# Recurrent phase rebalanced between VectorE and ScalarE: squares, key-input split, slot order and early query-input loads

A Trainium2 kernel in raw Bass, reviewed for correctness before it was run.

## The reference

~~~python
import jax, jax.numpy as jnp
from jax import lax
import numpy as np
D_MODEL = 1024
BATCH = 1
SEQ = 2048
DEPTH = 2
DEC_BATCH = 1
DEC_SEQ = 64
PAST_LEN = 2048
CHUNK = 64
N_A_LAYERS = DEPTH // 2
N_B_LAYERS = DEPTH - N_A_LAYERS
D_RNN = D_MODEL
GATE_BLOCK = 256
N_GATE_BLOCKS = D_RNN // GATE_BLOCK
CONV_W = 4
LRU_C = 8.0
HEAD_DIM = 64
N_HEADS = D_MODEL // HEAD_DIM
N_KV = 2
GROUP = N_HEADS // N_KV
WINDOW = 128
WIN_CHUNKS = WINDOW // CHUNK
EPS = 1e-6
NEG = -1e30
kernel_name = "yoco_rglru_swa_sink_stream_step"
def _rmsnorm(x, g):
    xf = x.astype(jnp.float32)
    y = xf * lax.rsqrt(jnp.mean(xf * xf, axis=-1, keepdims=True) + EPS)
    return (y * g.astype(jnp.float32)).astype(x.dtype)
def _causal_conv(u, buf, w, b):
    t = u.shape[1]
    up = jnp.concatenate([buf.astype(u.dtype), u], axis=1)
    out = b
    for j in range(CONV_W):
        out = out + w[j] * up[:, j:j + t]
    return out, up[:, -(CONV_W - 1):]
def _block_diag(u, w, b):
    bsz, t, _ = u.shape
    ub = u.reshape(bsz, t, N_GATE_BLOCKS, GATE_BLOCK)
    return jnp.einsum('btnc,ncd->btnd', ub, w).reshape(bsz, t, D_RNN) + b
def _rglru(u, h0, w_gx, b_gx, w_ga, b_ga, lam):
    uf = u.astype(jnp.float32)
    i_t = jax.nn.sigmoid(_block_diag(u, w_gx, b_gx).astype(jnp.float32))
    r_t = jax.nn.sigmoid(_block_diag(u, w_ga, b_ga).astype(jnp.float32))
    log_a = LRU_C * r_t * jax.nn.log_sigmoid(lam.astype(jnp.float32))
    a = jnp.exp(log_a)
    mult = jnp.sqrt(-jnp.expm1(2.0 * log_a))
    bx = mult * i_t * uf
    bx = bx.at[:, 0].add(a[:, 0] * h0.astype(jnp.float32))
    def combine(l, r):
        return (l[0] * r[0], r[0] * l[1] + r[1])
    _, h = lax.associative_scan(combine, (a, bx), axis=1)
    return h, h[:, -1]
def _layer_a(x, conv_buf, h0, norm_g, w_in, cw, cb, w_gx, b_gx, w_ga, b_ga, lam, w_out):
    u = _rmsnorm(x, norm_g) @ w_in
    xb, gate = jnp.split(u, 2, axis=-1)
    xc, new_buf = _causal_conv(xb, conv_buf, cw, cb)
    h, h_last = _rglru(xc, h0, w_gx, b_gx, w_ga, b_ga, lam)
    y = (h * jax.nn.silu(gate.astype(jnp.float32))).astype(x.dtype) @ w_out
    return x + y, new_buf.astype(conv_buf.dtype), h_last.astype(h0.dtype)
def _shared_kv(x, norm_g, w_kv, k_norm):
    bsz, t, _ = x.shape
    kv = _rmsnorm(x, norm_g) @ w_kv
    k, v = jnp.split(kv, 2, axis=-1)
    k = _rmsnorm(k.reshape(bsz, t, N_KV, HEAD_DIM), k_norm)
    v = v.reshape(bsz, t, N_KV, HEAD_DIM)
    return k, v
def _sink_attention(q, k, v, sink, valid):
    s = jnp.einsum('bnqhgd,bnkhd->bnhgqk', q.astype(jnp.float32), k.astype(jnp.float32))
    s = s * (HEAD_DIM ** -0.5)
    s = jnp.where(valid[None, :, None, None, None, :], s, NEG)
    sk = sink.astype(jnp.float32).reshape(1, 1, N_KV, GROUP, 1, 1)
    m = jnp.maximum(jnp.max(s, axis=-1, keepdims=True), sk)
    p = jnp.exp(s - m)
    denom = jnp.sum(p, axis=-1, keepdims=True) + jnp.exp(sk - m)
    return jnp.einsum('bnhgqk,bnkhd->bnqhgd', p / denom, v.astype(jnp.float32))
def _band_attend(q, k, v, sink):
    bsz, s = q.shape[:2]
    nc = s // CHUNK
    qc = q.reshape(bsz, nc, CHUNK, N_KV, GROUP, HEAD_DIM)
    pad = ((0, 0), (WINDOW, 0), (0, 0), (0, 0))
    kp = jnp.pad(k, pad).reshape(bsz, nc + WIN_CHUNKS, CHUNK, N_KV, HEAD_DIM)
    vp = jnp.pad(v, pad).reshape(bsz, nc + WIN_CHUNKS, CHUNK, N_KV, HEAD_DIM)
    kb = jnp.concatenate([kp[:, j:j + nc] for j in range(WIN_CHUNKS + 1)], axis=2)
    vb = jnp.concatenate([vp[:, j:j + nc] for j in range(WIN_CHUNKS + 1)], axis=2)
    key_pos = (jnp.arange(nc)[:, None] * CHUNK
               + jnp.arange((WIN_CHUNKS + 1) * CHUNK)[None, :] - WINDOW)
    o = _sink_attention(qc, kb, vb, sink, key_pos >= 0)
    return o.reshape(bsz, s, N_HEADS * HEAD_DIM)
def _step_attend(q, k_all, v_all, sink):
    bsz, t = q.shape[:2]
    qc = q.reshape(bsz, 1, t, N_KV, GROUP, HEAD_DIM)
    valid = jnp.ones((1, k_all.shape[1]), dtype=bool)
    o = _sink_attention(qc, k_all[:, None], v_all[:, None], sink, valid)
    return o.reshape(bsz, t, N_HEADS * HEAD_DIM)
def _layer_b(x, k_att, v_att, is_prompt, norm_g, w_in, q_norm, sink, w_out):
    bsz, t, _ = x.shape
    u = _rmsnorm(x, norm_g) @ w_in
    q, gate = jnp.split(u, 2, axis=-1)
    q = _rmsnorm(q.reshape(bsz, t, N_HEADS, HEAD_DIM), q_norm)
    if is_prompt:
        o = _band_attend(q, k_att, v_att, sink)
    else:
        o = _step_attend(q, k_att, v_att, sink)
    y = (o * jax.nn.silu(gate.astype(jnp.float32))).astype(x.dtype) @ w_out
    return x + y
def _trunk(x, conv_state, h_state, k_cache, v_cache, is_prompt, params):
    (norm_a, w_in_a, conv_w, conv_b, w_gate_x, b_gate_x, w_gate_a, b_gate_a, lru_lambda,
     w_out_a, norm_kv, w_kv, k_norm, norm_b, w_in_b, q_norm, sinks, w_out_b) = params
    new_conv, new_h = [], []
    k_att = v_att = k_buf = v_buf = None
    for layer in range(DEPTH):
        if layer < N_A_LAYERS:
            i = layer
            x, cbuf, hl = _layer_a(x, conv_state[i], h_state[i], norm_a[i], w_in_a[i], conv_w[i],
                                   conv_b[i], w_gate_x[i], b_gate_x[i], w_gate_a[i], b_gate_a[i],
                                   lru_lambda[i], w_out_a[i])
            new_conv.append(cbuf)
            new_h.append(hl)
        else:
            if layer == N_A_LAYERS:
                k_new, v_new = _shared_kv(x, norm_kv, w_kv, k_norm)
                if is_prompt:
                    k_att, v_att = k_new, v_new
                else:
                    k_att = jnp.concatenate([k_cache.astype(k_new.dtype), k_new], axis=1)
                    v_att = jnp.concatenate([v_cache.astype(v_new.dtype), v_new], axis=1)
                k_buf, v_buf = k_att[:, -WINDOW:], v_att[:, -WINDOW:]
            j = layer - N_A_LAYERS
            x = _layer_b(x, k_att, v_att, is_prompt, norm_b[j], w_in_b[j], q_norm[j], sinks[j],
                         w_out_b[j])
    return x, jnp.stack(new_conv), jnp.stack(new_h), k_buf, v_buf
def setup_inputs(seed: int = 0) -> dict:
    key = jax.random.key(seed)
    ks = jax.random.split(key, 32)
    f32 = jnp.float32
    nrm = lambda k, shape, scale: jax.random.normal(k, shape, f32) * scale
    u = jax.random.uniform(ks[14], (N_A_LAYERS, D_RNN), f32, 0.9, 0.999)
    return {
        "x_prompt": nrm(ks[0], (BATCH, SEQ, D_MODEL), 1.0),
        "x_sample": nrm(ks[1], (DEC_BATCH, DEC_SEQ, D_MODEL), 1.0),
        "state_conv": nrm(ks[2], (N_A_LAYERS, DEC_BATCH, CONV_W - 1, D_RNN), 1.0),
        "state_rglru": nrm(ks[3], (N_A_LAYERS, DEC_BATCH, D_RNN), 0.5),
        "cache_k_win": nrm(ks[4], (DEC_BATCH, WINDOW, N_KV, HEAD_DIM), 1.0),
        "cache_v_win": nrm(ks[5], (DEC_BATCH, WINDOW, N_KV, HEAD_DIM), 1.0),
        "norm_a": 1.0 + nrm(ks[6], (N_A_LAYERS, D_MODEL), 0.02),
        "w_in_a": nrm(ks[7], (N_A_LAYERS, D_MODEL, 2 * D_RNN), D_MODEL ** -0.5),
        "conv_w": nrm(ks[8], (N_A_LAYERS, CONV_W, D_RNN), CONV_W ** -0.5),
        "conv_b": nrm(ks[9], (N_A_LAYERS, D_RNN), 0.02),
        "w_gate_x": nrm(ks[10], (N_A_LAYERS, N_GATE_BLOCKS, GATE_BLOCK, GATE_BLOCK), GATE_BLOCK ** -0.5),
        "b_gate_x": nrm(ks[11], (N_A_LAYERS, D_RNN), 0.02),
        "w_gate_a": nrm(ks[12], (N_A_LAYERS, N_GATE_BLOCKS, GATE_BLOCK, GATE_BLOCK), GATE_BLOCK ** -0.5),
        "b_gate_a": nrm(ks[13], (N_A_LAYERS, D_RNN), 0.02),
        "lru_lambda": jnp.log(u) - jnp.log1p(-u),
        "w_out_a": nrm(ks[15], (N_A_LAYERS, D_RNN, D_MODEL), D_RNN ** -0.5),
        "norm_kv": 1.0 + nrm(ks[16], (D_MODEL,), 0.02),
        "w_kv": nrm(ks[17], (D_MODEL, 2 * N_KV * HEAD_DIM), D_MODEL ** -0.5),
        "k_norm": 1.0 + nrm(ks[18], (HEAD_DIM,), 0.02),
        "norm_b": 1.0 + nrm(ks[19], (N_B_LAYERS, D_MODEL), 0.02),
        "w_in_b": nrm(ks[20], (N_B_LAYERS, D_MODEL, 2 * N_HEADS * HEAD_DIM), D_MODEL ** -0.5),
        "q_norm": 1.0 + nrm(ks[21], (N_B_LAYERS, HEAD_DIM), 0.02),
        "sinks": nrm(ks[22], (N_B_LAYERS, N_HEADS), 0.5),
        "w_out_b": nrm(ks[23], (N_B_LAYERS, N_HEADS * HEAD_DIM, D_MODEL), (N_HEADS * HEAD_DIM) ** -0.5),
    }
def reference(x_prompt, x_sample, state_conv, state_rglru, cache_k_win, cache_v_win,
              norm_a, w_in_a, conv_w, conv_b, w_gate_x, b_gate_x, w_gate_a, b_gate_a, lru_lambda,
              w_out_a, norm_kv, w_kv, k_norm, norm_b, w_in_b, q_norm, sinks, w_out_b):
    params = (norm_a, w_in_a, conv_w, conv_b, w_gate_x, b_gate_x, w_gate_a, b_gate_a, lru_lambda,
              w_out_a, norm_kv, w_kv, k_norm, norm_b, w_in_b, q_norm, sinks, w_out_b)
    bp = x_prompt.shape[0]
    conv0 = jnp.zeros((N_A_LAYERS, bp, CONV_W - 1, D_RNN), x_prompt.dtype)
    h0 = jnp.zeros((N_A_LAYERS, bp, D_RNN), x_prompt.dtype)
    y_prompt, conv_p, h_p, k_p, v_p = _trunk(x_prompt, conv0, h0, None, None, True, params)
    y_sample, conv_s, h_s, k_s, v_s = _trunk(x_sample, state_conv, state_rglru, cache_k_win,
                                             cache_v_win, False, params)
    return (y_prompt, y_sample, conv_p, h_p, k_p, v_p, conv_s, h_s, k_s, v_s)
_drawn_inputs = setup_inputs
def setup_inputs(seed=0):
    import zlib
    import numpy as np
    out = dict(_drawn_inputs(seed))
    spreads = {}
    factors = {'b_gate_x': 7.186,
     'b_gate_a': 8.0,
     'norm_kv': 2.853,
     'k_norm': 2.835,
     'norm_b': 8.0,
     'q_norm': 8.0,
     'sinks': 8.0}
    for name, (base, spread) in spreads.items():
        noise = np.random.default_rng([zlib.crc32(name.encode()), seed]).standard_normal(out[name].shape)
        drawn = base * np.exp(spread * noise) if base else spread * noise
        out[name] = __import__('jax').numpy.asarray(drawn.astype(out[name].dtype))
    for name, factor in factors.items():
        out[name] = (out[name] * factor).astype(out[name].dtype)
    return out
~~~

## The kernel before

This version passed the check below.

Parts that the change does not touch are left out, as marked.

~~~python
from contextlib import ExitStack
import concourse.bass as bass
from concourse import mybir
from concourse.alu_op_type import AluOpType as ALU
F32 = mybir.dt.float32
F32R = mybir.dt.float32r
ACT = mybir.ActivationFunctionType
AX = mybir.AxisListType
P = 128
D = 1024
NB = D // P
SAMPLE = 64
PROMPT = 2048
TOTAL = SAMPLE + PROMPT
WINDOW = 128
CHUNK = 64
HEAD = 64
CONV = 4
HALO = CONV - 1
EPS = 1e-6
PT = 352
PN = TOTAL // PT
RT = 264
RN = TOTAL // RT
AT = 256
AN = PROMPT // AT
NG = 4
SLOTS_A, SLOTS_B, SLOTS_C = 8, 6, 2
UNITS_IN_A, UNITS_GATE, UNITS_KV, UNITS_OUT_A = 16, 4, 2, 8
U_A1 = 0
U_GATE = U_A1 + UNITS_IN_A
U_KV = U_GATE + UNITS_GATE
U_OUT_A = U_KV + UNITS_KV
U_B1 = U_OUT_A + UNITS_OUT_A
U_OUT_B = U_B1 + 16
UNITS = U_OUT_B + 8
# ... lines 37 to 54 left out
def build(nc, A):
    stack = ExitStack()
    with stack:
        def sem(name):
            return stack.enter_context(nc.semaphore(name))
        def sems(name, n):
            return [sem(f"{name}{i}") for i in range(n)]
        def tensors(where):
            def sb(name, shape, dt=F32):
                return where.enter_context(nc.sbuf_tensor(name, shape, dt))
# ... lines 65 to 85 left out
        banks = [stack.enter_context(nc.psum_tensor(f"bank{i}", [P, 512], F32)) for i in range(4, 8)]
        s_banks = stack.enter_context(nc.psum_tensor("s_banks", [P, 4, 512], F32))
        bank = [s_banks[:, i, :] for i in range(4)] + [b[:, :] for b in banks]
        N_CONST = 3
        G_A, G_KV, G_B, B_X, B_A, LAM, CB, H0, KN, QN = range(10)
        CW = 10
# ... lines 92 to 104 left out
        w_lo_b = msb("w_lo_b", [P, SLOTS_B, D], F32R)
        def slot(k, extra=None):
            if k < SLOTS_A:
                return w_hi_a[:, k, :], w_lo_a[:, k, :]
# ... lines 109 to 275 left out
        def nothing(s, j):
            pass
        def load_input(eng, m, s, blk):
            nx = m.x.shape[1]
            need(eng, m.x_lo, NB * s + blk + 1 - nx)
# ... lines 281 to 283 left out
        def high_input(eng, m, s, par, blk):
# ... lines 285 to 288 left out
            nc.scalar.activation(m.hi[par][:, blk, :], m.x[:, blk % nx, :], ACT.Copy,
                                 scale=vec[:, m.gain, blk:blk + 1]).then_inc(m.x_hi, 1)
            need(eng, m.sq_added, n)
            nc.scalar.activation(m.sq[:, 0, :], m.x[:, blk % nx, :], ACT.Square).then_inc(m.sq_done, 1)
        def low_input(eng, m, s, par, blk):
            nx, n = m.x.shape[1], NB * s + blk
            eng.wait_ge(m.x_hi, n + 1)
            nc.vector.scalar_tensor_tensor(out=m.lo[par][:, blk, :], in0=m.x[:, blk % nx, :],
                                           scalar=vec[:, m.gain, blk:blk + 1], in1=m.hi[par][:, blk, :].bitcast(F32),
                                           op0=ALU.mult, op1=ALU.subtract).then_inc(m.x_lo, 1)
            eng.wait_ge(m.sq_done, n + 1)
            if blk == 0:
                need(eng, m.ms_done, s)
                nc.vector.tensor_copy(m.acc[:, 0, :], m.sq[:, 0, :]).then_inc(m.sq_added, 1)
            else:
                eng.wait_ge(m.sq_added, n)
                nc.vector.tensor_tensor(m.acc[:, 0, :], m.acc[:, 0, :], m.sq[:, 0, :], ALU.add)\
                  .then_inc(m.sq_added, 1)
        def run_project(eng, m, body):
            if m.first_weights:
# ... lines 309 to 314 left out
        def project_sync(eng, m, starts):
            def body(s, par):
                for j in range(2 * NB):
# ... lines 318 to 321 left out
                    if known(s, 1, PN):
# ... lines 323 to 330 left out
                        eng.dma_start(dst[:, j % NB, cols(t * PT, PT)], m.out[:, place(j), :])\
                           .then_inc(m.stored[place(j)], 16)
            run_project(eng, m, body)
            for stored in m.stored:
                eng.wait_ge(stored, 16 * PN * NB // 2)
        def project_scalar(eng, m, after):
            def body(s, par):
# ... lines 338 to 343 left out
                for j in range(2 * NB):
# ... lines 345 to 355 left out
                    if known(s, 1, PN):
                        if m.heads and 2 <= j < NB + 2:
# ... lines 358 to 360 left out
                            nc.scalar.activation(m.qstd[:, :], bank[5 + q % 2][:, 0:PT], ACT.Sqrt,
                                                 scale=1.0 / HEAD, bias=eps[:, 0:1]).then_inc(m.qstd_done, 1)
                        if j >= NB:
                            eng.wait_ge(m.evacuated, 2 * NB * t + j + 1)
# ... lines 365 to 371 left out
        LW_TERMS = 8
        LW_STEPS = 5 + 2 * LW_TERMS + 4
        def decays(eng):
# ... lines 375 to 392 left out
            nc.vector.tensor_scalar(neg_decay[:, :], tmp, -4.0, None, ALU.mult)
            nc.vector.tensor_scalar(decay[:, :], tmp, 4.0, None, ALU.mult).then_inc(lw_step, 1)
        def project_vector(eng, m, after):
            def norm_head(t, q):
# ... lines 397 to 480 left out
        def project_tensor(eng, m, after):
# ... lines 482 to 486 left out
            def body(s, par):
# ... lines 488 to 490 left out
                for j in range(2 * NB):
# ... lines 492 to 501 left out
                    if j == 0:
                        eng.wait_ge(m.sq_added, NB * (t + 1))
                        need(eng, m.std_done, t)
                        nc.tensor.matmul(m.sum_bank[:, 0:PT], ones[:, :], m.acc[:, 0, :], start=True, stop=True)\
# ... lines 506 to 510 left out
        VECTOR_UNITS = 4
# ... lines 512 to 514 left out
        SLOTS_IN_B = (list(range(UNITS_GATE)) + list(range(UNITS_GATE + UNITS_KV, SLOTS_A + SLOTS_B))
                      + list(range(UNITS_GATE, UNITS_GATE + UNITS_KV)) + [SLOTS_A + SLOTS_B, SLOTS_A + SLOTS_B + 1])
        SLOTS_OUT_B = [k for k in SLOTS_IN_B if k < SLOTS_A]
        def slot_of(u):
            if u < U_GATE:
                return slot(u - U_A1, a1.extra)
            if u < U_B1:
                return slot(u - U_GATE)
            return slot(SLOTS_IN_B[u - U_B1], b1.extra) if u < U_OUT_B else slot(SLOTS_OUT_B[u - U_OUT_B])
        def high_part(eng, u, freed=None, count=0):
            eng.wait_ge(raw_loaded[u % 2], 16 * (u // 2 + 1))
            if freed is not None:
                eng.wait_ge(freed, count)
            nc.scalar.activation(slot_of(u)[0], raw[:, u % 2, :], ACT.Copy).then_inc(w_high, 1)
        def low_part(eng, ops, u):
            high, low = slot_of(u)
# ... lines 531 to 542 left out
        def input_place(s, j):
            blk = j if isinstance(s, int) and s == 0 else j - 3
            return blk if known(s, 0, PN - 1) and 0 <= blk < NB else None
        def project_unit(m, s, j):
            if not isinstance(s, int):
                return None
            if m.first_weights and s == 0 and j in (0, 2, 4, 6, 8):
                return (m.unit + j // 2,)
            if m.first_weights and s == 1 and j + 5 < 2 * NB:
                return (m.unit + 5 + j,)
            if not m.first_weights and s == 1 and 1 <= j <= 7:
                return m.unit + 8 + j, r.kv_mm, NB * RN
            if s == PN and j:
                last_use = SLOTS_IN_B if m.heads else list(range(2 * NB))
                for k in range(m.next_units):
                    if j == last_use.index(SLOTS_OUT_B[k] if m.heads else k) + 1:
                        return m.unit + 2 * NB + k, m.proj_done, 2 * NB * (PN - 1) + j
            return None
        def recurrent_units(s, g):
            own = {(1, 1): 11, (1, 2): 12, (1, 3): 13}
# ... lines 563 to 568 left out
            out = []
            for k in behind.get((s, g), ()):
                if k < UNITS_GATE:
                    freed, count = r.gates_done, 4 * NG * RN
                else:
                    freed, count = r.out_done, NB * (RN - 1) + k - UNITS_GATE + 1
                out.append((U_B1 + k, freed, count))
            return out
        xc_src = A["xc"].rearrange("(b p) t -> p b t", p=P)
        sga_src = A["sga"].rearrange("(b p) t -> p b t", p=P)
        x_src = A["xT"].rearrange("(b p) t -> p b t", p=P)
        x1_dst = A["x1"].rearrange("(b p) t -> p b t", p=P)
        conv0 = A["conv0"].rearrange("(b p) t -> p b t", p=P)
        def back_pair(s, g):
            t, pair, lag = (s - 1, g - 2, 1) if g >= 2 else (s - 2, g + 2, 2)
            return (t, 2 * pair) if known(s, lag, RN - 1 + lag) else None
        EARLY = {(PN, 9): 0, (PN, 13): 1}
        def run_recurrent(eng, turn, last, after=None):
            def body(s, par):
                for g in range(NG):
                    if not (isinstance(s, int) and s == 0 and g < len(EARLY)):
                        turn(s, par, g)
                    if after:
                        after(s, g)
            run_steps(eng, 2, RN - 2, last, body)
        def ahead(s, par, g):
            if g < NG - 1:
                return (s, g + 1) if known(s, 0, RN - 1) else None
            return (s + 1, 0) if known(s, 0, RN - 2) else None
        def queries_inputs(s, g):
            at = {(RN, 2): (0,), (RN, 3): (1, 2), (RN + 1, 0): (3, 4), (RN + 1, 1): (5, 6, 7)}
            return at.get((s, g), ()) if isinstance(s, int) else ()
        def lagged(s, par, g, d):
            if g >= d:
                return (s, par, g - d) if known(s, 0, RN - 1) else None
            return (s - 1, 1 - par, g - d + NG) if known(s, 1, RN) else None
        def recurrent_sync(eng):
            def load_branch(s, g):
                need(eng, r.ix_done, NG * (s - 1) + g + 1)
                eng.dma_start(r.xc[:, g, :, :], xc_src[:, 2 * g:2 * g + 2, cols(s * RT, RT)])\
                   .then_inc(r.xc_loaded[g], 16)
            def load_gate(s, g):
                n, q = NG * s + g, g % 2
                need(eng, r.y_done, n - 1)
                eng.dma_start(r.sg[:, q, :, :], sga_src[:, 2 * g:2 * g + 2, cols(s * RT, RT)])\
                   .then_inc(r.sg_loaded[q], 16)
            def load_x(pair, q):
                t, blk = pair[0], pair[1] + q
                need(eng, r.x1_stored[q], 16 * (NB // 2 * t + blk // 2))
                need(eng, r.sq_done, NB * t + blk - 1)
                need(eng, r.x1_low, NB * t + blk - 1)
                eng.dma_start(r.x1[:, q, :], x_src[:, blk, cols(t * RT, RT)]).then_inc(r.x_loaded[q], 16)
            def store_x1(pair, q):
                t, blk = pair[0], pair[1] + q
                eng.wait_ge(r.resid_done, NB * t + blk + 1)
                eng.dma_start(x1_dst[:, blk, cols(t * RT, RT)], r.x1[:, q, :]).then_inc(r.x1_stored[q], 16)
            def body(s, par):
                for g in range(NG):
                    if isinstance(s, int) and (s, g) == (RN + 1, 3):
                        for stored in r.x1_stored:
                            eng.wait_ge(stored, 16 * RN * NB // 2)
                        eng.sem_inc(r.x1_free, 1)
                    pair = back_pair(s, g)
                    behind = back_pair(s, g + 1) if g < NG - 1 else back_pair(s + 1, 0)
                    if g < 2 and known(s, 1, RN - 1):
                        load_branch(s, g + 2)
                    if g >= 2 and known(s, 0, RN - 2):
                        load_branch(s + 1, g - 2)
                    if pair:
                        store_x1(pair, 0)
                    if known(s, 0, RN - 1) and not (isinstance(s, int) and s == 0 and g < 2):
                        load_gate(s, g)
                    if behind:
                        load_x(behind, 0)
                    if pair:
                        store_x1(pair, 1)
                    if behind:
                        load_x(behind, 1)
                    if known(s, 2, RN + 1) and g == 3:
                        t = s - 2
                        eng.wait_ge(r.kv_read, 2 * (t + 1))
                        eng.dma_start(A["v"][:, cols(t * RT, RT)], r.v[:, :]).then_inc(r.v_stored, 16)
                        eng.wait_ge(r.k_done, t + 1)
                        eng.dma_start(A["k"][:, cols(t * RT, RT)], r.k[:, :]).then_inc(r.k_stored, 16)
                    if isinstance(s, int) and (s, g) == (RN, 2):
                        eng.wait_ge(r.y_low, NG * RN)
                        for stored in r.x1_stored:
                            eng.wait_ge(stored, 16 * NB)
                        for blk in range(4):
                            load_input(eng, b1, 0, blk)
                    for blk in {(RN, 3): (4,), (RN + 1, 0): (5, 6), (RN + 1, 1): (7,)}.get((s, g), ()) \
                            if isinstance(s, int) else ():
                        load_input(eng, b1, 0, blk)
            def start():
                eng.wait_ge(a1.proj_done, 2 * NB * (PN - 1))
                for stored in a1.stored[0:2]:
                    eng.wait_ge(stored, 16 * NB // 2)
                for g in range(NG):
                    load_branch(0, g)
            def start_gates():
                eng.wait_ge(a1.ms_done, PN)
                eng.wait_ge(a1.halo_set, NB * PN)
                for stored in a1.stored[2:4]:
                    eng.wait_ge(stored, 16 * NB // 2)
                load_gate(0, 0)
                load_gate(0, 1)
            project_sync(eng, a1, {0: start, NB: start_gates})
            run_steps(eng, 2, RN - 2, RN + 2, body)
            for state, name in ((halo_sample, "conv_sample"), (halo, "conv_prompt")):
                eng.dma_start(A[name].rearrange("(b p) t -> p b t", p=P), state[:, :, :]).then_inc(misc_stored, 16)
            eng.wait_ge(r.h_kept, NG * RN)
            eng.dma_start(A["h_prompt"], h_last[:, :]).then_inc(misc_stored, 16)
            eng.dma_start(A["h_sample"], h_sample[:, :]).then_inc(misc_stored, 16)
            eng.wait_ge(misc_stored, 64)
            eng.wait_ge(r.v_stored, 16 * RN)
            eng.wait_ge(r.k_stored, 16 * RN)
            for i in range(2):
                eng.wait_ge(r.x1_stored[i], 16 * RN * NB // 2)
            eng.sem_inc(recurrent_stored, 1)
        def recurrent_vector(eng):
            def high(s, g):
                n, q = NG * s + g, g % 2
                eng.wait_ge(r.xc_loaded[g], 16 * (s + 1))
                need(eng, r.gates_done, 4 * (n - 1))
                nc.vector.tensor_copy(r.xc_hi[:, q, :, :], r.xc[:, g, :, :]).then_inc(r.xc_high, 1)
            def one_minus(s, par, g):
                n, q = NG * s + g, g % 2
                eng.wait_ge(r.a2_done, n + 1)
                nc.vector.scalar_tensor_tensor(out=r.th[:, q, :, :], in0=r.tr[:, q, :, :], scalar=1.0,
                                               in1=r.th[:, q, :, :], op0=ALU.add, op1=ALU.mult).then_inc(r.m2_done, 1)
            def gated_input(s, par, g):
                n, q = NG * s + g, g % 2
                eng.wait_ge(r.gates_read, 4 * n + 4)
                nc.vector.scalar_tensor_tensor(out=r.ti[:, q, :, :], in0=r.ti[:, q, :, :], scalar=1.0,
                                               in1=r.xc[:, g, :, :], op0=ALU.add, op1=ALU.mult).then_inc(r.ix_done, 1)
            def scan(s, par, g):
                n, q = NG * s + g, g % 2
                first = isinstance(s, int) and s == 0
                eng.wait_ge(r.bx_done, n + 1)
                need(eng, r.h_kept, n - NG + 1)
                for blk in range(2):
                    c = 2 * g + blk
                    if first:
                        nc.vector.tensor_tensor_scan(r.th[:, q, blk, 0:SAMPLE], r.a[:, q, blk, 0:SAMPLE],
                                                     r.ti[:, q, blk, 0:SAMPLE], vec[:, H0, c:c + 1],
                                                     ALU.mult, ALU.add)
                        i = nc.vector.tensor_tensor_scan(r.th[:, q, blk, SAMPLE:RT], r.a[:, q, blk, SAMPLE:RT],
# ... lines 716 to 721 left out
                if first:
                    nc.vector.tensor_copy(h_sample[:, 2 * g:2 * g + 2], r.th[:, q, :, SAMPLE - 1])
                nc.vector.tensor_copy(h_last[:, 2 * g:2 * g + 2], r.th[:, q, :, RT - 1]).then_inc(r.h_kept, 1)
            def y_high(s, par, g):
                n, q = NG * s + g, g % 2
                eng.wait_ge(r.y_done, n + 1)
                need(eng, r.out_done, NB * (s - 1))
                nc.vector.tensor_copy(r.y_hi[par][:, 2 * g:2 * g + 2, :], r.th[:, q, :, :]).then_inc(r.y_high, 1)
            def residual(pair, q):
                t, blk = pair[0], pair[1] + q
                mth = NB * t + blk
                eng.wait_ge(r.out_done, mth + 1)
                eng.wait_ge(r.x_loaded[q], 16 * (NB // 2 * t + blk // 2 + 1))
                nc.vector.tensor_tensor(r.x1[:, q, :], bank[4 + q][:, 0:RT], r.x1[:, q, :], ALU.add)\
                  .then_inc(r.resid_done, 1)
                eng.wait_ge(r.resid_done, mth + 1)
                need(eng, r.kv_mm, mth - 1)
                nc.vector.tensor_scalar(r.x1_hi[:, q, :], r.x1[:, q, :], vec[:, G_KV, blk:blk + 1], None, ALU.mult)\
                  .then_inc(r.x1_high, 1)
                need(eng, r.sq_added, mth - 1)
                nc.vector.tensor_tensor(r.sq[:, q, :], r.x1[:, q, :], r.x1[:, q, :], ALU.mult).then_inc(r.sq_done, 1)
                eng.wait_ge(r.x1_high, mth + 1)
                nc.vector.scalar_tensor_tensor(out=r.x1_lo[:, q, :], in0=r.x1[:, q, :],
                                               scalar=vec[:, G_KV, blk:blk + 1], in1=r.x1_hi[:, q, :].bitcast(F32),
                                               op0=ALU.mult, op1=ALU.subtract).then_inc(r.x1_low, 1)
            def add_square(pair, q):
                t, blk = pair[0], pair[1] + q
                mth = NB * t + blk
                eng.wait_ge(r.sq_done, mth + 1)
                if blk == 0:
                    need(eng, r.ms_done, t)
                    nc.vector.tensor_copy(r.acc[:, :], r.sq[:, q, :]).then_inc(r.sq_added, 1)
                else:
                    eng.wait_ge(r.sq_added, mth)
                    nc.vector.tensor_tensor(r.acc[:, :], r.acc[:, :], r.sq[:, q, :], ALU.add).then_inc(r.sq_added, 1)
            def tail_read(t):
                eng.wait_ge(r.std_done, t + 1)
                need(eng, r.kv_read, 2 * t)
                nc.vector.reciprocal(r.rstd[:, :], r.std[:, :]).then_inc(r.rstd_done, 1)
                eng.wait_ge(r.rstd_done, t + 1)
                eng.wait_ge(r.kv_mm, NB * (t + 1))
                need(eng, r.k_stored, 16 * t)
                nc.vector.tensor_tensor(r.k[:, :], bank[6][:, 0:RT], r.rstd[:, :], ALU.mult).then_inc(r.kv_read, 1)
                need(eng, r.v_stored, 16 * t)
                nc.vector.tensor_tensor(r.v[:, :], bank[7][:, 0:RT], r.rstd[:, :], ALU.mult).then_inc(r.kv_read, 1)
                eng.wait_ge(r.kv_read, 2 * t + 1)
                need(eng, r.kms_done, t)
                nc.vector.tensor_tensor(r.k2[:, :], r.k[:, :], r.k[:, :], ALU.mult).then_inc(r.k2_done, 1)
            def tail_norm(t):
                eng.wait_ge(r.kstd_done, t + 1)
                nc.vector.reciprocal(r.std[:, :], r.std[:, :]).then_inc(r.krec_done, 1)
                eng.wait_ge(r.krec_done, t + 1)
                nc.vector.scalar_tensor_tensor(out=r.k[:, :], in0=r.k[:, :], scalar=vec[:, KN, 0:1], in1=r.std[:, :],
                                               op0=ALU.mult, op1=ALU.mult).then_inc(r.k_done, 1)
            def turn(s, par, g):
                one, two, pair = lagged(s, par, g, 1), lagged(s, par, g, 2), back_pair(s, g)
                if isinstance(s, int) and (s, g) == (0, 0):
                    high(0, 0)
                if ahead(s, par, g):
                    high(*ahead(s, par, g))
                if one:
                    one_minus(*one)
                if two:
                    scan(*two)
                if one:
                    gated_input(*one)
                if pair:
                    residual(pair, 0)
                if two:
                    y_high(*two)
                if known(s, 2, RN + 1) and g == 2:
                    tail_read(s - 2)
                if known(s, 2, RN + 1) and g == 3:
                    tail_norm(s - 2)
                if pair:
                    add_square(pair, 0)
                    residual(pair, 1)
                    add_square(pair, 1)
            def after_project(s, j):
                if isinstance(s, int) and (s, j) == (PN, NB):
                    decays(eng)
                if isinstance(s, int) and (s, j) in ((PN, 7), (PN, 12)):
                    turn(0, 0, 0 if j == 7 else 1)
            def after_slot(s, g):
                for blk in queries_inputs(s, g):
                    low_input(eng, b1, 0, 0, blk)
            project_vector(eng, a1, after_project)
            run_recurrent(eng, turn, RN + 2, after_slot)
            eng.wait_ge(r.x1_free, 1)
        def recurrent_scalar(eng):
            def multiplier(s, par, g):
                n, q = NG * s + g, g % 2
                eng.wait_ge(r.m2_done, n + 1)
                nc.scalar.activation(r.th[:, q, :, :], r.th[:, q, :, :], ACT.Sqrt, scale=0.25).then_inc(r.mult_done, 1)
            def gates(s, g):
                n, q = NG * s + g, g % 2
                need(eng, r.scan_done, 2 * (n - 1))
                for mat, dst in enumerate((r.ti, r.tr)):
                    for blk in range(2):
                        c = 2 * g + blk
                        eng.wait_ge(r.gates_done, 4 * n + 2 * mat + blk + 1)
                        nc.scalar.activation(dst[:, q, blk, :], bank[2 * mat + blk][:, 0:RT], ACT.Tanh, scale=0.5,
                                             bias=half_bias[:, mat, c:c + 1]).then_inc(r.gates_read, 1)
                eng.wait_ge(r.gates_read, 4 * n + 4)
                for blk in range(2):
                    c = 2 * g + blk
                    nc.scalar.activation(r.a[:, q, blk, :], r.tr[:, q, blk, :], ACT.Exp, scale=neg_decay[:, c:c + 1],
                                         bias=neg_decay[:, c:c + 1]).then_inc(r.decayed, 1)
                need(eng, r.y_low, n - 1)
                for blk in range(2):
                    c = 2 * g + blk
                    nc.scalar.activation(r.th[:, q, blk, :], r.tr[:, q, blk, :], ACT.Tanh, scale=decay[:, c:c + 1],
                                         bias=decay[:, c:c + 1]).then_inc(r.decayed, 1)
                eng.wait_ge(r.decayed, 4 * n + 4)
                nc.scalar.activation(r.tr[:, q, :, :], r.a[:, q, :, :], ACT.Square).then_inc(r.a2_done, 1)
            def turn(s, par, g):
                one, t = lagged(s, par, g, 1), s - 2
                if isinstance(s, int) and (s, g) == (0, 0):
                    eng.wait_ge(lw_step, LW_STEPS)
                if one:
                    multiplier(*one)
                if known(s, 2, RN + 1) and g == 2:
                    eng.wait_ge(r.ms_done, t + 1)
                    need(eng, r.k_done, t)
                    nc.scalar.activation(r.std[:, :], bank[5][:, 0:RT], ACT.Sqrt, scale=1.0 / D,
                                         bias=eps[:, 0:1]).then_inc(r.std_done, 1)
                if known(s, 2, RN + 1) and g == 3:
                    eng.wait_ge(r.rstd_done, t + 1)
                    eng.wait_ge(r.kms_done, t + 1)
                    nc.scalar.activation(r.std[:, :], bank[5][:, 0:RT], ACT.Sqrt, scale=1.0 / HEAD,
                                         bias=eps[:, 0:1]).then_inc(r.kstd_done, 1)
                if known(s, 0, RN - 1):
                    gates(s, g)
                for unit in recurrent_units(s, g):
                    high_part(eng, *unit)
            def after_project(s, j):
                if isinstance(s, int) and (s, j) in EARLY:
                    turn(0, 0, EARLY[s, j])
            def after_slot(s, g):
                for blk in queries_inputs(s, g):
                    high_input(eng, b1, 0, 0, blk)
            project_scalar(eng, a1, after_project)
            run_recurrent(eng, turn, RN + 2, after_slot)
        def recurrent_gpsimd(eng):
            def low(s, g):
                n, q = NG * s + g, g % 2
                eng.wait_ge(r.xc_high, n + 1)
                need(eng, r.gates_done, 4 * (n - 1))
                nc.gpsimd.tensor_tensor(r.xc_lo[:, q, :, :], r.xc[:, g, :, :],
                                        r.xc_hi[:, q, :, :].bitcast(F32), ALU.subtract).then_inc(r.xc_low, 1)
            def output(s, par, g):
                n, q = NG * s + g, g % 2
                eng.wait_ge(r.h_kept, n + 1)
                eng.wait_ge(r.sg_loaded[q], 16 * (2 * s + g // 2 + 1))
# ... lines 876 to 878 left out
                nc.gpsimd.tensor_tensor(r.y_lo[par][:, 2 * g:2 * g + 2, :], r.th[:, q, :, :],
                                        r.y_hi[par][:, 2 * g:2 * g + 2, :].bitcast(F32), ALU.subtract)\
                  .then_inc(r.y_low, 1)
            def scan_input(s, par, g):
                n, q = NG * s + g, g % 2
                eng.wait_ge(r.ix_done, n + 1)
                eng.wait_ge(r.mult_done, n + 1)
# ... lines 886 to 906 left out
        def recurrent_tensor(eng):
            def gates(s, g):
                n, q = NG * s + g, g % 2
                eng.wait_ge(w_split, U_GATE + g + 1)
                eng.wait_ge(r.xc_low, n + 1)
# ... lines 912 to 920 left out
            def kv(t, blk):
                mth = NB * t + blk
                eng.wait_ge(r.x1_low, mth + 1)
                if blk == 0:
                    need(eng, r.kv_read, 2 * t)
                    eng.wait_ge(w_split, U_KV + 2)
                for o in range(2):
                    w = slot(UNITS_GATE + o)
                    for i, (pw, px) in enumerate(three):
                        mm = nc.tensor.matmul(bank[6 + o][:, 0:RT], w[pw][:, blk * P:(blk + 1) * P],
                                              (r.x1_hi, r.x1_lo)[px][:, blk % 2, :],
                                              start=(blk == 0 and i == 0), stop=(blk == NB - 1 and i == 2))
                mm.then_inc(r.kv_mm, 1)
            def out(t, tp, blk):
                mth = NB * t + blk
                if blk == 0:
                    eng.wait_ge(r.y_low, NG * (t + 1))
                if blk == 1:
                    need(eng, r.std_done, t)
                if blk == 3:
                    need(eng, r.kstd_done, t)
                eng.wait_ge(w_split, U_OUT_A + blk + 1)
                need(eng, r.resid_done, mth - 1)
                w = slot(UNITS_GATE + UNITS_KV + blk)
                for i, (kt, (pw, px)) in enumerate((kt, c) for kt in range(NB) for c in three):
# ... lines 946 to 948 left out
            def token_sum(t):
                eng.wait_ge(r.sq_added, NB * (t + 1))
                eng.wait_ge(r.resid_done, NB * (t + 1))
                nc.tensor.matmul(bank[5][:, 0:RT], ones[:, :], r.acc[:, :], start=True, stop=True)\
                  .then_inc(r.ms_done, 1)
            def key_sum(t, last):
                eng.wait_ge(r.k2_done, t + 1)
                if not last:
                    eng.wait_ge(r.resid_done, NB * (t + 1) + 2)
                nc.tensor.matmul(bank[5][:, 0:RT], head_ones[:, :], r.k2[:, :], start=True, stop=True)\
                  .then_inc(r.kms_done, 1)
# ... lines 960 to 987 left out
            run_recurrent(eng, turn, RN + 2)
            eng.wait_ge(r.gates_read, 4 * NG * RN)
            project_tensor(eng, b1, after_queries)
        q_src = A["qn"].rearrange("(b p) t -> p b t", p=P)
# ... lines 992 to 995 left out
        LAST = AN + 1
# ... lines 997 to 1012 left out
        def attention_sync(eng):
# ... lines 1014 to 1046 left out
            def start():
                eng.wait_ge(b1.proj_done, 2 * NB * (PN - 1))
                eng.wait_ge(b1.x_lo, NB * PN)
                eng.wait_ge(b1.sq_done, NB * PN)
                for stored in b1.stored:
                    eng.wait_ge(stored, 16 * NB // 2)
                tile(0, 0)
                tile(1, 1)
# ... lines 1055 to 1068 left out
            project_sync(eng, b1, {0: start})
            eng.wait_ge(b1.proj_done, 2 * NB * PN)
            tile_gate(0, 0)
            tile_gate(1, 1)
# ... lines 1073 to 1081 left out
            for q in range(2):
                eng.wait_ge(m.stored[q], 16 * (4 * (AN - 1) + 8))
            eng.wait_ge(misc_stored, 160)
        def run_attention(eng, body):
# ... lines 1086 to 1095 left out
        def attention_tensor(eng):
# ... lines 1097 to 1152 left out
            def output(ts, tp, blk, width):
                nth = NB * (ts - 1) + blk
                last = isinstance(ts, int) and ts == AN
                eng.wait_ge(w_split, U_OUT_B + blk + 1)
                eng.wait_ge(m.y_low, 2 + 8 * ts)
                need(eng, m.added, nth - 1 if last and blk else nth)
                w = slot_of(U_OUT_B + blk)
# ... lines 1160 to 1164 left out
            def body(s, par):
                for i in range(units(s)):
# ... lines 1167 to 1174 left out
                    if i == 0:
                        transpose_v(s, par)
            eng.wait_ge(b1.evacuated, 2 * NB * PN)
            run_attention(eng, body)
            s, par = LAST, LAST % 2
# ... lines 1180 to 1291 left out
        def attention_scalar(eng):
            def store(ts, blk, width):
                nth = NB * (ts - 1) + blk
                eng.wait_ge(m.added, nth + 1)
                eng.dma_start(y_dst[:, blk, cols((ts - 1) * AT + SAMPLE, AT)], m.out[:, blk % 2, 0:AT])\
                   .then_inc(m.stored[blk % 2], 16)
                if width > AT:
                    eng.dma_start(y_dst[:, blk, 0:SAMPLE], m.out[:, blk % 2, AT:width]).then_inc(m.stored[blk % 2], 16)
            def exps(s, i):
                u, q = unit_of(s, i), i % 2
# ... lines 1302 to 1315 left out
            def read_pt_a(s, i):
                u = unit_of(s, i)
                eng.wait_ge(m.t_done, u + 1)
                need(eng, m.pv_done, u)
                nc.scalar.activation(m.pt_a[:, :], bank[4][:, :], ACT.Copy).then_inc(m.pta_done, 1)
            def read_v(s, par):
                n = 1 if isinstance(s, int) and s == 0 else 4
                eng.wait_ge(m.vt_done, s + 1)
                nc.scalar.activation(m.v[par][:, 0:n, :], bank[4][:, 0:n * P].rearrange("p (a b) -> p a b", a=n),
                                     ACT.Copy).then_inc(m.va_done, 1)
            def body(s, par):
                for i in range(units(s)):
# ... lines 1328 to 1344 left out
        def attention_gpsimd(eng):
            def low(s, par, i):
                u, q = unit_of(s, i), i % 2
                eng.wait_ge(m.y_high, u + 1)
                nc.gpsimd.tensor_tensor(y_part(m.y_lo, s, par, i), m.y[:, q, :, :],
                                        y_part(m.y_hi, s, par, i).bitcast(F32), ALU.subtract).then_inc(m.y_low, 1)
            run_attention(eng, lambda s, par: [low(s, par, i) for i in range(units(s))])
        block = stack.enter_context(nc.Block())
        @block.sync
        def _(eng):
            nc.disable_value_cache = True
            eng.dma_start(vec[:, :, :], A["vec"]).then_inc(const_loaded, 16)
            eng.dma_start(sink[:, :], A["sinks"]).then_inc(const_loaded, 16)
            eng.dma_start(halo[:, :, :], conv0).then_inc(const_loaded, 16)
# ... lines 1359 to 1379 left out
        def _(eng):
            eng.wait_ge(const_loaded, 16 * N_CONST)
            nc.scalar.activation(lw[:, 0, :], vec[:, LAM, :], ACT.Abs).then_inc(lw_act, 1)
            eng.wait_ge(lw_act, 1)
            nc.scalar.activation(lw[:, 1, :], lw[:, 0, :], ACT.Exp, scale=-1.0).then_inc(lw_act, 1)
            eng.wait_ge(const_made, 3)
            recurrent_scalar(eng)
# ... lines 1387 to 1389 left out
        def _(eng):
# ... lines 1391 to 1397 left out
            eng.wait_ge(const_loaded, 16 * N_CONST)
            nc.vector.tensor_scalar(neg_sink[:, :], sink[:, :], -1.0, None, ALU.mult).then_inc(const_made, 1)
            nc.vector.tensor_scalar(kq_scale[:, :], vec[:, QN, 0:1], HEAD ** -0.5, None, ALU.mult)\
              .then_inc(const_made, 1)
# ... lines 1402 to 1411 left out
INPUTS = {"xT": (D, TOTAL), "conv0": (D, HALO), "k0": (P, WINDOW), "v0": (P, WINDOW),
          "weights": (UNITS, P, D), "vec": (P, 16, NB), "sinks": (P, 8)}
OUTPUTS = {"yT": (D, TOTAL), "conv_prompt": (D, HALO), "conv_sample": (D, HALO), "h_prompt": (P, NB),
           "h_sample": (P, NB), "k_prompt": (P, WINDOW), "v_prompt": (P, WINDOW), "k_sample": (P, WINDOW),
           "v_sample": (P, WINDOW)}
SCRATCH = {"xc": (D, TOTAL), "sga": (D, TOTAL), "x1": (D, TOTAL), "qn": (D, TOTAL), "sgb": (D, TOTAL),
           "k": (P, TOTAL), "v": (P, TOTAL)}
def layout(inputs):
# ... lines 1420 to 1430 left out
    def heads(v):
        return np.tile(np.tile(v, 2)[:, None], (1, NB))
# ... lines 1433 to 1446 left out
def program(nc):
    aps = {}
    for kind, group in (("ExternalInput", INPUTS), ("ExternalOutput", OUTPUTS), ("Internal", SCRATCH)):
        for name, shape in group.items():
            aps[name] = nc.dram_tensor(f"{name}_dram", shape, F32, kind=kind).ap()
# ... lines 1452 to 1472 left out
~~~

## The change

The change shortens VectorE's share of each recurrent slot. ScalarE now makes the scaled high part of the residual stream and its square (`keys_high`), while VectorE squares the decay inside `one_minus`. The second block of each pair is finished at the start of the following slot, through `pair_before`, so neither engine waits on the block just produced. The sync engine issues the first query-projection loads at the head of its slot, so they do not queue behind the `load_x` waits, which now resolve later.

~~~diff
--- before.py
+++ after.py
@@ -581,8 +581,10 @@
         conv0 = A["conv0"].rearrange("(b p) t -> p b t", p=P)
         def back_pair(s, g):
             t, pair, lag = (s - 1, g - 2, 1) if g >= 2 else (s - 2, g + 2, 2)
             return (t, 2 * pair) if known(s, lag, RN - 1 + lag) else None
+        def pair_before(s, g):
+            return back_pair(s, g - 1) if g else back_pair(s - 1, NG - 1)
         EARLY = {(PN, 9): 0, (PN, 13): 1}
         def run_recurrent(eng, turn, last, after=None):
             def body(s, par):
                 for g in range(NG):
@@ -628,8 +630,17 @@
                         for stored in r.x1_stored:
                             eng.wait_ge(stored, 16 * RN * NB // 2)
                         eng.sem_inc(r.x1_free, 1)
                     pair = back_pair(s, g)
+                    if isinstance(s, int) and (s, g) == (RN, 2):
+                        eng.wait_ge(r.y_low, NG * RN)
+                        for stored in r.x1_stored:
+                            eng.wait_ge(stored, 16 * NB)
+                        for blk in range(4):
+                            load_input(eng, b1, 0, blk)
+                    for blk in {(RN, 3): (4,), (RN + 1, 0): (5, 6), (RN + 1, 1): (7,)}.get((s, g), ()) \
+                            if isinstance(s, int) else ():
+                        load_input(eng, b1, 0, blk)
                     behind = back_pair(s, g + 1) if g < NG - 1 else back_pair(s + 1, 0)
                     if g < 2 and known(s, 1, RN - 1):
                         load_branch(s, g + 2)
                     if g >= 2 and known(s, 0, RN - 2):
@@ -649,17 +660,8 @@
                         eng.wait_ge(r.kv_read, 2 * (t + 1))
                         eng.dma_start(A["v"][:, cols(t * RT, RT)], r.v[:, :]).then_inc(r.v_stored, 16)
                         eng.wait_ge(r.k_done, t + 1)
                         eng.dma_start(A["k"][:, cols(t * RT, RT)], r.k[:, :]).then_inc(r.k_stored, 16)
-                    if isinstance(s, int) and (s, g) == (RN, 2):
-                        eng.wait_ge(r.y_low, NG * RN)
-                        for stored in r.x1_stored:
-                            eng.wait_ge(stored, 16 * NB)
-                        for blk in range(4):
-                            load_input(eng, b1, 0, blk)
-                    for blk in {(RN, 3): (4,), (RN + 1, 0): (5, 6), (RN + 1, 1): (7,)}.get((s, g), ()) \
-                            if isinstance(s, int) else ():
-                        load_input(eng, b1, 0, blk)
             def start():
                 eng.wait_ge(a1.proj_done, 2 * NB * (PN - 1))
                 for stored in a1.stored[0:2]:
                     eng.wait_ge(stored, 16 * NB // 2)
@@ -692,8 +694,11 @@
                 need(eng, r.gates_done, 4 * (n - 1))
                 nc.vector.tensor_copy(r.xc_hi[:, q, :, :], r.xc[:, g, :, :]).then_inc(r.xc_high, 1)
             def one_minus(s, par, g):
                 n, q = NG * s + g, g % 2
+                eng.wait_ge(r.decayed, 4 * n + 4)
+                nc.vector.tensor_tensor(r.tr[:, q, :, :], r.a[:, q, :, :], r.a[:, q, :, :], ALU.mult)\
+                  .then_inc(r.a2_done, 1)
                 eng.wait_ge(r.a2_done, n + 1)
                 nc.vector.scalar_tensor_tensor(out=r.th[:, q, :, :], in0=r.tr[:, q, :, :], scalar=1.0,
                                                in1=r.th[:, q, :, :], op0=ALU.add, op1=ALU.mult).then_inc(r.m2_done, 1)
             def gated_input(s, par, g):
@@ -733,14 +738,11 @@
                 eng.wait_ge(r.out_done, mth + 1)
                 eng.wait_ge(r.x_loaded[q], 16 * (NB // 2 * t + blk // 2 + 1))
                 nc.vector.tensor_tensor(r.x1[:, q, :], bank[4 + q][:, 0:RT], r.x1[:, q, :], ALU.add)\
                   .then_inc(r.resid_done, 1)
-                eng.wait_ge(r.resid_done, mth + 1)
-                need(eng, r.kv_mm, mth - 1)
-                nc.vector.tensor_scalar(r.x1_hi[:, q, :], r.x1[:, q, :], vec[:, G_KV, blk:blk + 1], None, ALU.mult)\
-                  .then_inc(r.x1_high, 1)
-                need(eng, r.sq_added, mth - 1)
-                nc.vector.tensor_tensor(r.sq[:, q, :], r.x1[:, q, :], r.x1[:, q, :], ALU.mult).then_inc(r.sq_done, 1)
+            def keys_low(pair, q):
+                t, blk = pair[0], pair[1] + q
+                mth = NB * t + blk
                 eng.wait_ge(r.x1_high, mth + 1)
                 nc.vector.scalar_tensor_tensor(out=r.x1_lo[:, q, :], in0=r.x1[:, q, :],
                                                scalar=vec[:, G_KV, blk:blk + 1], in1=r.x1_hi[:, q, :].bitcast(F32),
                                                op0=ALU.mult, op1=ALU.subtract).then_inc(r.x1_low, 1)
@@ -776,28 +778,33 @@
             def turn(s, par, g):
                 one, two, pair = lagged(s, par, g, 1), lagged(s, par, g, 2), back_pair(s, g)
                 if isinstance(s, int) and (s, g) == (0, 0):
                     high(0, 0)
+                last_pair = pair_before(s, g)
                 if ahead(s, par, g):
                     high(*ahead(s, par, g))
                 if one:
                     one_minus(*one)
+                if last_pair:
+                    keys_low(last_pair, 1)
+                    add_square(last_pair, 1)
                 if two:
                     scan(*two)
+                if pair:
+                    residual(pair, 0)
                 if one:
                     gated_input(*one)
-                if pair:
-                    residual(pair, 0)
                 if two:
                     y_high(*two)
+                if pair:
+                    keys_low(pair, 0)
+                    add_square(pair, 0)
                 if known(s, 2, RN + 1) and g == 2:
                     tail_read(s - 2)
                 if known(s, 2, RN + 1) and g == 3:
                     tail_norm(s - 2)
                 if pair:
-                    add_square(pair, 0)
                     residual(pair, 1)
-                    add_square(pair, 1)
             def after_project(s, j):
                 if isinstance(s, int) and (s, j) == (PN, NB):
                     decays(eng)
                 if isinstance(s, int) and (s, j) in ((PN, 7), (PN, 12)):
@@ -831,14 +838,24 @@
                 for blk in range(2):
                     c = 2 * g + blk
                     nc.scalar.activation(r.th[:, q, blk, :], r.tr[:, q, blk, :], ACT.Tanh, scale=decay[:, c:c + 1],
                                          bias=decay[:, c:c + 1]).then_inc(r.decayed, 1)
-                eng.wait_ge(r.decayed, 4 * n + 4)
-                nc.scalar.activation(r.tr[:, q, :, :], r.a[:, q, :, :], ACT.Square).then_inc(r.a2_done, 1)
+            def keys_high(pair, q):
+                t, blk = pair[0], pair[1] + q
+                mth = NB * t + blk
+                eng.wait_ge(r.resid_done, mth + 1)
+                need(eng, r.kv_mm, mth - 1)
+                nc.scalar.activation(r.x1_hi[:, q, :], r.x1[:, q, :], ACT.Copy, scale=vec[:, G_KV, blk:blk + 1])\
+                  .then_inc(r.x1_high, 1)
+                need(eng, r.sq_added, mth - 1)
+                nc.scalar.activation(r.sq[:, q, :], r.x1[:, q, :], ACT.Square).then_inc(r.sq_done, 1)
             def turn(s, par, g):
                 one, t = lagged(s, par, g, 1), s - 2
+                pair, last_pair = back_pair(s, g), pair_before(s, g)
                 if isinstance(s, int) and (s, g) == (0, 0):
                     eng.wait_ge(lw_step, LW_STEPS)
+                if last_pair:
+                    keys_high(last_pair, 1)
                 if one:
                     multiplier(*one)
                 if known(s, 2, RN + 1) and g == 2:
                     eng.wait_ge(r.ms_done, t + 1)
@@ -849,8 +866,10 @@
                     eng.wait_ge(r.rstd_done, t + 1)
                     eng.wait_ge(r.kms_done, t + 1)
                     nc.scalar.activation(r.std[:, :], bank[5][:, 0:RT], ACT.Sqrt, scale=1.0 / HEAD,
                                          bias=eps[:, 0:1]).then_inc(r.kstd_done, 1)
+                if pair:
+                    keys_high(pair, 0)
                 if known(s, 0, RN - 1):
                     gates(s, g)
                 for unit in recurrent_units(s, g):
                     high_part(eng, *unit)
~~~

## The check

The check is the build for the chip, then a run in the instruction-level simulator with its race detector on. The run must end, and the outputs must be finite and agree with the reference within bounds. The ways it can end:

A. it passes
B. a data race: two accesses to the same memory (SBUF, PSUM or DRAM) that nothing orders, a PSUM bank conflict among them
C. a semaphore race: a wait that different increments can meet, or an increment or clear that is not ordered with a wait and can change what the wait sees
D. deadlock or hang: instructions wait on each other for ever, whether the build finds the cycle, the simulator stops, or the run times out
E. NaN or inf turns up in an output or on the way
F. wrong values: finite, but they differ from the reference by more than the check allows
G. a read of memory that was never written or still holds another tile's data, or an access out of bounds
H. the build refuses the kernel: no space, an operand or instruction that the hardware rules do not allow, or a check of the builder such as low-precision accumulation
I. the chip stops the program with an error

## The review, before the run

**Decay square (`r.tr`, `r.a`, `r.th`).** ScalarE writes `tr`, `a` and `th`, and the last four activations raise `r.decayed` to 4n+4. VectorE waits `r.decayed, 4 * n + 4` before overwriting `tr` with a·a, then waits its own `a2_done`. ScalarE reuses slot q at n+2 behind `need(eng, r.scan_done, 2 * (n - 1))`. That scan follows `bx_done`, `mult_done` and `m2_done`, so VectorE's new read of `a` and write of `tr` are covered. The ScalarE wait that was removed guarded only the moved square.

**`r.x1`.** VectorE writes it, and ScalarE reads it after `resid_done ≥ mth+1`. The reload waits on `x1_stored`, `sq_done ≥ mth-1` and `x1_low ≥ mth-1`. The Copy's read is covered because `keys_low` waits `x1_high`. Safe.

**`r.x1_hi`, `r.x1_lo`.** ScalarE waits `kv_mm ≥ mth-1`, so kv of mth-2 has finished with both halves. `keys_low` writes `x1_lo` after `x1_high ≥ mth+1` and inherits that order. The Copy with a per-partition scale into F32R is the form `high_input` already uses.

**`r.sq`, `r.acc`.** ScalarE waits `sq_added ≥ mth-1` before reusing a slot, and VectorE waits `sq_done ≥ mth+1`. With blk 0, `add_square` waits `ms_done ≥ t`, so `token_sum` has read the old total.

**Counts and edges.** RN is 8. `back_pair` is live from (1,2) to (9,1), so `pair_before` is live from (1,3) to (9,2), inside the RN+2 steps. At (2,0) it gives tile 0, block 2. At (1,0) it asks `known(0, 1, 8)` and gives None. Each block gets one `x1_high`, `sq_done`, `x1_low` and `sq_added`, in block order. Each of `a2_done`, `x1_high` and `sq_done` has one incrementing engine.

**Deadlock, slot n:**
- VectorE: high(n+1), `one_minus`(n-1), odd block of the last pair, scan(n-2), `residual`(0), gated input, `y_high`, `keys_low`(0), tail, `residual`(1).
- ScalarE: `keys_high`(last, 1), multiplier, std or kstd, `keys_high`(pair, 0), gates(n).
- `load_x(behind, 1)` now resolves only in VectorE's slot n+1. That point needs `load_branch`(n+2), which sync issued earlier in slot n. The loaded block is first used at the end of slot n+1. No cycle.
- At (s,2), `token_sum` needs the odd block's `sq_added`, which comes before `residual` and needs nothing from std. `kv(t+1, 0)` already needed `kv_read`, hence std, so it could not precede `token_sum` before either.
- At (s,3), `key_sum` needs `k2_done` and `resid_done`, both from slot (s,2). kstd, `keys_high` and `tail_norm` follow.

**Query loads.** The schedule 0–3, 4, 5–6, 7 against consumption 0, 1–2, 3–4, 5–7 matches a ring of four. Block 4 needs `x_lo ≥ 1`, from the end of (RN,2). Blocks 5 and 6 need 2 and 3, from (RN,3). Block 7 needs 4, from (RN+1,0). All come from earlier slots whose `x1` loads sync has already issued. The `y_low` and `x1_stored` waits moved with the loads.

**Phase hand-over.** `x1_free` covers only the store DMAs. VectorE has itself waited for the last `x1_high` and `sq_done` by (RN+1,2). ScalarE's std and kstd waits order it behind VectorE's last reads of `r.x1`, `r.x1_hi` and `r.sq`.

**Numerics.** The products and the rounding to F32R are the same operations on another engine.

**Least trust.** TensorE's `turn` is not shown. `x1_low` of an odd block now sits behind `one_minus`(n), which needs gates(n). Issuing that kv before gates(n) in the same slot would hang. Issuing gates(n+1) before the slot's first `out` would also hang, because ScalarE's gates(n) now follows `keys_high(pair, 0)`. Gates first with lagged kv is the natural order and is safe. A `high_part` wait on a later slot's `out_done` would be a similar hazard, but units 4–8 need only blocks 0–4.

Chances: A 0.72, B 0.07, C 0.02, D 0.13, E 0.01, F 0.02, G 0.01, H 0.02, I 0.00.

Forecast: A

## The result

The version passed the check. It also gave the right result on a Trainium2 chip.

## An earlier try

An earlier version of this change deadlocked:

~~~text
DeadlockException: Deadlock detected!
simulate(): machine quiescent with 23 timeline(s) still parked — deadlock:
  core 0 I-10414: parked on SemWait { wait: SyncWait { sync_type: semaphore, id: 186, ant_name: Some("b1_x_hi"), wait_mode: sem_ge_imm, wait_value: Some(1), wait_reg: None }, receive_overhead_ns: 7 }
  core 0 I-10416: parked on DeviceAcquire { device: Engine { engine: DVE, component: WAIT_STAGE }, role: OTHER, parts: DeviceParts { mask: 65535, mode: 0 } }
  core 0 I-10418: parked on DeviceAcquire { device: Engine { engine: DVE, component: WAIT_STAGE }, role: OTHER, parts: DeviceParts { mask: 65535, mode: 0 } }
  core 0 I-10420: parked on DeviceAcquire { device: Engine { engine: DVE, component: WAIT_STAGE }, role: OTHER, parts: DeviceParts { mask: 65535, mode: 0 } }
  core 0 I-17198: parked on DeviceAcquire { device: Engine { engine: PE, component: WAIT_STAGE }, role: OTHER, parts: DeviceParts { mask: 65535, mode: 0 } }
  core 0 I-17198: parked on SemWait { wait: SyncWait { sync_type: semaphore, id: 170, ant_name: Some("r_x1_low"), wait_mode: sem_ge_imm, wait_value: Some(58), wait_reg: None }, receive_overhead_ns: 29 }
[cut]
~~~

From that version to this one:

~~~diff
--- before.py
+++ after.py
@@ -625,18 +625,27 @@
                 eng.wait_ge(r.resid_done, NB * t + blk + 1)
                 eng.dma_start(x1_dst[:, blk, cols(t * RT, RT)], r.x1[:, q, :]).then_inc(r.x1_stored[q], 16)
             def body(s, par):
                 for g in range(NG):
                     if isinstance(s, int) and (s, g) == (RN + 1, 3):
                         for stored in r.x1_stored:
                             eng.wait_ge(stored, 16 * RN * NB // 2)
                         eng.sem_inc(r.x1_free, 1)
                     pair = back_pair(s, g)
+                    if isinstance(s, int) and (s, g) == (RN, 2):
+                        eng.wait_ge(r.y_low, NG * RN)
+                        for stored in r.x1_stored:
+                            eng.wait_ge(stored, 16 * NB)
+                        for blk in range(4):
+                            load_input(eng, b1, 0, blk)
+                    for blk in {(RN, 3): (4,), (RN + 1, 0): (5, 6), (RN + 1, 1): (7,)}.get((s, g), ()) \
+                            if isinstance(s, int) else ():
+                        load_input(eng, b1, 0, blk)
                     behind = back_pair(s, g + 1) if g < NG - 1 else back_pair(s + 1, 0)
                     if g < 2 and known(s, 1, RN - 1):
                         load_branch(s, g + 2)
                     if g >= 2 and known(s, 0, RN - 2):
                         load_branch(s + 1, g - 2)
                     if pair:
                         store_x1(pair, 0)
                     if known(s, 0, RN - 1) and not (isinstance(s, int) and s == 0 and g < 2):
                         load_gate(s, g)
@@ -646,27 +655,18 @@
                         store_x1(pair, 1)
                     if behind:
                         load_x(behind, 1)
                     if known(s, 2, RN + 1) and g == 3:
                         t = s - 2
                         eng.wait_ge(r.kv_read, 2 * (t + 1))
                         eng.dma_start(A["v"][:, cols(t * RT, RT)], r.v[:, :]).then_inc(r.v_stored, 16)
                         eng.wait_ge(r.k_done, t + 1)
                         eng.dma_start(A["k"][:, cols(t * RT, RT)], r.k[:, :]).then_inc(r.k_stored, 16)
-                    if isinstance(s, int) and (s, g) == (RN, 2):
-                        eng.wait_ge(r.y_low, NG * RN)
-                        for stored in r.x1_stored:
-                            eng.wait_ge(stored, 16 * NB)
-                        for blk in range(4):
-                            load_input(eng, b1, 0, blk)
-                    for blk in {(RN, 3): (4,), (RN + 1, 0): (5, 6), (RN + 1, 1): (7,)}.get((s, g), ()) \
-                            if isinstance(s, int) else ():
-                        load_input(eng, b1, 0, blk)
             def start():
                 eng.wait_ge(a1.proj_done, 2 * NB * (PN - 1))
                 for stored in a1.stored[0:2]:
                     eng.wait_ge(stored, 16 * NB // 2)
                 for g in range(NG):
                     load_branch(0, g)
             def start_gates():
                 eng.wait_ge(a1.ms_done, PN)
                 eng.wait_ge(a1.halo_set, NB * PN)
~~~

## Which parts matter

Each of these was run through the same check:

- the change without its part at lines 632 to 661 (from `behind = back_pair(s, g + 1) if g < NG - 1 else back_pair(s + 1, 0)`) of the kernel before: deadlocked ("DeadlockException: Deadlock detected! / simulate(): machine quiescent with 23 timeline(s) still parked — deadlock: /   core 0 I-10414: parked on SemWait { wait: SyncWait { sync_type: semaphore, id: 186, ant_name: Some("b1_x_hi"), wait_mode: sem_ge_imm, wait_value: Some(1), wait_reg: None }, receive_overhead_ns: 7 }")
- the change without its part at lines 835 to 853 (from `eng.wait_ge(r.decayed, 4 * n + 4)`) of the kernel before: failed with a data race ("RaceCondition: Single-core race (core 0) / READ(r_tr) without proper synchronization with prior op WRITE(r_tr) which is DVE instruction #581, but this READ is only synchronized with DVE instructions through #577. / Prior Instruction I-9122 : DVE TensorTensor wait:S[r_decayed]>=4 out=[dt.float32@r_tr_set:[[1056, 128], [1, 528]]] in=[dt.float32@r_a_set:[[1056, 128], [1, 528]], dt.float32@r_a_set:[[1056, 128], [1, 528]]] op=AluOpType.mult  update:S[r_a2_done]++1")

## Why

**The place that decided it: query loads behind `load_x`.** With RN = 8, `back_pair(8, 2)` is (7, 0), so slot (8,2) handles blocks 56 and 57. The sync engine's `behind` there is (7, 2), whose odd block is 59. `load_x(behind, 1)` therefore waits for `r.sq_done` ≥ 58 and `r.x1_low` ≥ 58, that is, for block 57 to be squared and split.

Before the change, `residual(pair, 1)` did both inside VectorE's turn (8,2). Now ScalarE makes the square in `keys_high(last_pair, 1)` and VectorE makes the low part in `keys_low(last_pair, 1)`, both at turn (8,3). `run_recurrent` calls `turn` and then `after`, so `after_slot(8,2)` comes earlier on both engines. There, `high_input` and `low_input` handle query block 0.

In the earlier try, sync issued query blocks 0–3 after `load_x(behind, 1)` in the same slot. In code order:

- Sync stood at `load_x` in (8,2), ahead of the query loads, and needed ScalarE's turn (8,3).
- ScalarE stood in `after_slot(8,2)`, ahead of turn (8,3), and needed query block 0. Its load wait is in lines left out.
- VectorE waited there for `b1_x_hi` ≥ 1, the first printed park, which matches `low_input` of block 0.
- TensorE waited for `r_x1_low` ≥ 58, which matches `kv(7, 1)`.

The run without the part at lines 632 to 661 deadlocks with the same first line.

At the head of (8,2), the last `load_x` ahead of the loads is that of slot (8,1). That one needs counts of 56, made early in turn (8,2) and so before `after_slot(8,2)`. `r.y_low` ≥ 32 depends on the last group's `y_high`, which VectorE issues in turn (8,1). By the same count, blocks 4 to 7 are consumed one slot later, or stand behind no late `load_x`. They could probably have stayed at the end; this was not run.

**The decay square.** `one_minus` waits `r.decayed, 4 * n + 4`, which covers two Exp and two Tanh per group. VectorE therefore overwrites `r.tr` only after ScalarE's last read of it. VectorE's own read then follows its wait on `r.a2_done`. For this to work, `a2_done` must have one producer.

The run without lines 835 to 853 left out `keys_high` and its calls, and left ScalarE's `Square` in place beside VectorE's multiply. The detector reported a read of `r_tr` unordered with the TensorTensor that updates `r_a2_done`. The likely reader is the `scalar_tensor_tensor` in `one_minus`, whose wait ScalarE's increment could meet, but the excerpt does not name it.

**The residual buffers.** `keys_high` waits `resid_done` ≥ mth+1 before it reads `r.x1`, `kv_mm` ≥ mth-1 before it rewrites `r.x1_hi`, and `sq_added` ≥ mth-1 before it rewrites `r.sq`. `keys_low` waits `x1_high` ≥ mth+1. The reload of `r.x1` waits on both `sq_done` and `x1_low`, so the reads on both engines are covered. Dropping the `sq_done` wait would let the reload overtake the square; this was not run.

**Numerics.** The low part is computed against the high part actually stored, so a different rounding of the high part on ScalarE is largely absorbed by `x1_lo`.

**Not settled.** The race run had no `keys_high`, so it tests none of the waits inside it. TensorE's `turn` is left out; the pass shows its order is compatible but not by what margin.

## On a chip

This version also gave the right result on a Trainium2 chip, so the usual gap is closed for that run, though one run does not cover every engine timing. VectorE's write of `r.tr` and its read in the next instruction are separated by the `a2_done` wait in the code. The Trainium skill's VectorE page states that the pipeline drain alone does not make such a same-engine read safe.

## The review in hindsight

The forecast was right, and the step that carried it was the slot-by-slot deadlock count, with its observation that "`load_x(behind, 1)` now resolves only in VectorE's slot n+1".

There is one real gap. That observation was followed only through `load_branch` and the pair's own use of the block, ending in "No cycle." For the query loads, the review worked out blocks 4 to 7, but for blocks 0–3 it went no further than the ring-of-four match and "The `y_low` and `x1_stored` waits moved with the loads." Block 0 is the critical one: it is consumed in `after_slot(8,2)`, the slot in which sync loads it. Had the loads come after `load_x` there, the kernel would have hung, as the earlier try did. The diff's move of those lines and `queries_inputs` at `(RN, 2): (0,)` were enough to show that this check was due.

The review placed its least trust in TensorE's hidden `turn`. The runs show that the order of issue on the sync engine was a fragile part; none of them varied TensorE's order.

"The products and the rounding to F32R are the same operations on another engine" was stated with no support beyond the Copy form that `high_input` already uses. For the high part, the stronger argument is that the low part is taken from the stored high part; it does not cover the squares.

## What to carry to other kernels

When work is deferred to the next slot, recheck every wait that the work used to satisfy in its own slot, and everything queued behind that wait on an in-order issuing engine. A load consumed in the same slot must not stand behind a wait that only the next slot can satisfy. When an operation moves to another engine and keeps its semaphore, remove the old producer in the same change: in the run that left it in place, the detector reported a data race.
